# Chunked relative-bias broadcast on the sync queue, shorter vector-engine split lead, and later input transposes on the tensor engine

A Trainium2 kernel in raw Bass, reviewed for correctness before it was run.

## The reference

~~~python
import math
import jax, jax.numpy as jnp
from jax import lax
import numpy as np
D_MODEL = 2048
BATCH = 1
SEQ = 256
DEPTH = 2
HEAD_DIM = 64
BLOCK = 128
WINDOW = 128
A_HEADS = D_MODEL // HEAD_DIM
A_KV_HEADS = 4
A_GROUP = A_HEADS // A_KV_HEADS
A_Q_DIM = A_HEADS * HEAD_DIM
A_KV_DIM = A_KV_HEADS * HEAD_DIM
B_HEADS = D_MODEL // HEAD_DIM
B_DIM = B_HEADS * HEAD_DIM
REL_BUCKETS = 32
REL_MAX_DIST = 128
D_FF = 5632
CONV_WIDTH = 3
LN_EPS = 1e-5
ALPHA = (2 * DEPTH) ** 0.25
BETA = (8 * DEPTH) ** -0.25
SCALE = HEAD_DIM ** -0.5
N_A_LAYERS = (DEPTH + 1) // 2
N_B_LAYERS = DEPTH // 2
kernel_name = 'hybrid_swa_sink_fox_convffn_deepnorm'
def layer_norm(x, g, b):
    xf = x.astype(jnp.float32)
    mu = jnp.mean(xf, axis=-1, keepdims=True)
    xc = xf - mu
    var = jnp.mean(xc * xc, axis=-1, keepdims=True)
    y = xc * lax.rsqrt(var + LN_EPS)
    return (y * g.astype(jnp.float32) + b.astype(jnp.float32)).astype(x.dtype)
def t5_causal_bucket(dist):
    n = jnp.maximum(dist, 0)
    max_exact = REL_BUCKETS // 2
    nf = jnp.maximum(n, 1).astype(jnp.float32)
    large = max_exact + (jnp.log(nf / max_exact) / math.log(REL_MAX_DIST / max_exact)
                         * (REL_BUCKETS - max_exact)).astype(jnp.int32)
    large = jnp.minimum(large, REL_BUCKETS - 1)
    return jnp.where(n < max_exact, n, large)
def swa_sink_attention(x, w_qkv, w_o, sinks, rel_bias):
    B, S, _ = x.shape
    nb = S // BLOCK
    qkv = x @ w_qkv
    q = qkv[..., :A_Q_DIM].reshape(B, nb, BLOCK, A_KV_HEADS, A_GROUP, HEAD_DIM)
    k = qkv[..., A_Q_DIM:A_Q_DIM + A_KV_DIM].reshape(B, nb, BLOCK, A_KV_HEADS, HEAD_DIM)
    v = qkv[..., A_Q_DIM + A_KV_DIM:].reshape(B, nb, BLOCK, A_KV_HEADS, HEAD_DIM)
    def with_prev(t):
        prev = jnp.concatenate([jnp.zeros_like(t[:, :1]), t[:, :-1]], axis=1)
        return jnp.concatenate([prev, t], axis=2)
    kb, vb = with_prev(k), with_prev(v)
    s = jnp.einsum('bnqkgd,bnskd->bnkgqs', q, kb).astype(jnp.float32) * SCALE
    qi = jnp.arange(BLOCK)
    kj = jnp.arange(2 * BLOCK)
    dist = (BLOCK + qi)[:, None] - kj[None, :]
    bias = rel_bias.astype(jnp.float32)[t5_causal_bucket(dist)]
    bias = jnp.transpose(bias, (2, 0, 1)).reshape(A_KV_HEADS, A_GROUP, BLOCK, 2 * BLOCK)
    kpos = jnp.arange(nb)[:, None] * BLOCK + kj[None, :] - BLOCK
    mask = ((dist >= 0) & (dist < WINDOW))[None] & (kpos >= 0)[:, None, :]
    mask = mask[:, None, None]
    s = jnp.where(mask, s + bias, -jnp.inf)
    sink = sinks.astype(jnp.float32).reshape(A_KV_HEADS, A_GROUP, 1, 1)
    m = jnp.maximum(jnp.max(s, axis=-1, keepdims=True), sink)
    p = jnp.exp(s - m)
    p = p / (jnp.sum(p, axis=-1, keepdims=True) + jnp.exp(sink - m))
    o = jnp.einsum('bnkgqs,bnskd->bnqkgd', p.astype(v.dtype), vb).reshape(B, S, A_Q_DIM)
    return o @ w_o
def forgetting_attention(x, w_qkvf, f_bias, w_o):
    B, S, _ = x.shape
    nb = S // BLOCK
    proj = x @ w_qkvf
    q = proj[..., :B_DIM].reshape(B, S, B_HEADS, HEAD_DIM).transpose(0, 2, 1, 3)
    k = proj[..., B_DIM:2 * B_DIM].reshape(B, S, B_HEADS, HEAD_DIM).transpose(0, 2, 1, 3)
    v = proj[..., 2 * B_DIM:3 * B_DIM].reshape(B, S, B_HEADS, HEAD_DIM).transpose(0, 2, 1, 3)
    fz = proj[..., 3 * B_DIM:].astype(jnp.float32) + f_bias.astype(jnp.float32)
    cum = jnp.cumsum(jax.nn.log_sigmoid(fz), axis=1).transpose(0, 2, 1)
    kpos = jnp.arange(S)
    def block(i):
        start = i * BLOCK
        qb = lax.dynamic_slice_in_dim(q, start, BLOCK, axis=2)
        cb = lax.dynamic_slice_in_dim(cum, start, BLOCK, axis=2)
        s = (jnp.einsum('bhqd,bhkd->bhqk', qb, k).astype(jnp.float32) * SCALE
             + cb[..., :, None] - cum[:, :, None, :])
        qpos = start + jnp.arange(BLOCK)
        s = jnp.where(kpos[None, :] <= qpos[:, None], s, -jnp.inf)
        p = jax.nn.softmax(s, axis=-1)
        return jnp.einsum('bhqk,bhkd->bqhd', p.astype(v.dtype), v)
    o = lax.map(block, jnp.arange(nb))
    o = jnp.transpose(o, (1, 0, 2, 3, 4)).reshape(B, S, B_DIM)
    return o @ w_o
def conv_ffn(x, w_up, conv_w, conv_b, w_down):
    h = x @ w_up
    c = h.shape[-1]
    h = lax.conv_general_dilated(h, conv_w[:, None, :].astype(h.dtype), window_strides=(1,),
                                 padding=[(CONV_WIDTH - 1, 0)],
                                 dimension_numbers=('NWC', 'WIO', 'NWC'),
                                 feature_group_count=c) + conv_b
    g, u = h[..., :D_FF], h[..., D_FF:]
    return (jax.nn.silu(g) * u) @ w_down
def setup_inputs(seed: int = 0) -> dict:
    key = jax.random.key(seed)
    ks = jax.random.split(key, 20)
    nrm = jax.random.normal
    f32 = jnp.float32
    x = nrm(ks[0], (BATCH, SEQ, D_MODEL), f32)
    din = D_MODEL ** -0.5
    a_w_qkv = jnp.concatenate([
        nrm(ks[1], (N_A_LAYERS, D_MODEL, A_Q_DIM), f32) * din,
        nrm(ks[2], (N_A_LAYERS, D_MODEL, A_KV_DIM), f32) * din,
        nrm(ks[3], (N_A_LAYERS, D_MODEL, A_KV_DIM), f32) * (din * BETA)], axis=-1)
    a_w_o = nrm(ks[4], (N_A_LAYERS, A_Q_DIM, D_MODEL), f32) * (A_Q_DIM ** -0.5 * BETA)
    a_sinks = nrm(ks[5], (N_A_LAYERS, A_HEADS), f32) * 0.5
    rel_bias = nrm(ks[6], (REL_BUCKETS, A_HEADS), f32) * 0.5
    b_w_qkvf = jnp.concatenate([
        nrm(ks[7], (N_B_LAYERS, D_MODEL, B_DIM), f32) * din,
        nrm(ks[8], (N_B_LAYERS, D_MODEL, B_DIM), f32) * din,
        nrm(ks[9], (N_B_LAYERS, D_MODEL, B_DIM), f32) * (din * BETA),
        nrm(ks[10], (N_B_LAYERS, D_MODEL, B_HEADS), f32) * (din * 0.5)], axis=-1)
    b_f_bias = 3.0 + 0.5 * nrm(ks[11], (N_B_LAYERS, B_HEADS), f32)
    b_w_o = nrm(ks[12], (N_B_LAYERS, B_DIM, D_MODEL), f32) * (B_DIM ** -0.5 * BETA)
    ffn_w_up = nrm(ks[13], (DEPTH, D_MODEL, 2 * D_FF), f32) * (din * BETA)
    ffn_conv_w = nrm(ks[14], (DEPTH, CONV_WIDTH, 2 * D_FF), f32) * (CONV_WIDTH ** -0.5)
    ffn_conv_b = nrm(ks[15], (DEPTH, 2 * D_FF), f32) * 0.02
    ffn_w_down = nrm(ks[16], (DEPTH, D_FF, D_MODEL), f32) * (D_FF ** -0.5 * BETA)
    ln_g = 1.0 + 0.02 * nrm(ks[17], (DEPTH, 2, D_MODEL), f32)
    ln_b = 0.02 * nrm(ks[18], (DEPTH, 2, D_MODEL), f32)
    return {'x': x, 'a_w_qkv': a_w_qkv, 'a_w_o': a_w_o, 'a_sinks': a_sinks, 'rel_bias': rel_bias,
            'b_w_qkvf': b_w_qkvf, 'b_f_bias': b_f_bias, 'b_w_o': b_w_o,
            'ffn_w_up': ffn_w_up, 'ffn_conv_w': ffn_conv_w, 'ffn_conv_b': ffn_conv_b,
            'ffn_w_down': ffn_w_down, 'ln_g': ln_g, 'ln_b': ln_b}
def reference(x, a_w_qkv, a_w_o, a_sinks, rel_bias, b_w_qkvf, b_f_bias, b_w_o,
              ffn_w_up, ffn_conv_w, ffn_conv_b, ffn_w_down, ln_g, ln_b):
    for i in range(DEPTH):
        j = i // 2
        if i % 2 == 0:
            y = swa_sink_attention(x, a_w_qkv[j], a_w_o[j], a_sinks[j], rel_bias)
        else:
            y = forgetting_attention(x, b_w_qkvf[j], b_f_bias[j], b_w_o[j])
        x = layer_norm(ALPHA * x + y, ln_g[i, 0], ln_b[i, 0])
        y = conv_ffn(x, ffn_w_up[i], ffn_conv_w[i], ffn_conv_b[i], ffn_w_down[i])
        x = layer_norm(ALPHA * x + y, ln_g[i, 1], ln_b[i, 1])
    return x
_drawn_inputs = setup_inputs
def setup_inputs(seed=0):
    import zlib
    import numpy as np
    out = dict(_drawn_inputs(seed))
    spreads = {}
    factors = {'a_sinks': 30.76, 'rel_bias': 3.714, 'b_f_bias': 34.2, 'ffn_conv_b': 8.0}
    for name, (base, spread) in spreads.items():
        noise = np.random.default_rng([zlib.crc32(name.encode()), seed]).standard_normal(out[name].shape)
        drawn = base * np.exp(spread * noise) if base else spread * noise
        out[name] = __import__('jax').numpy.asarray(drawn.astype(out[name].dtype))
    for name, factor in factors.items():
        out[name] = (out[name] * factor).astype(out[name].dtype)
    return out
~~~

## The kernel before

This version passed the check below.

Parts that the change does not touch are left out, as marked.

~~~python
import math
from contextlib import ExitStack
import concourse.bass as bass
from concourse import mybir
FP32 = mybir.dt.float32
F32R = mybir.dt.float32r
ALU = mybir.AluOpType
ACT = mybir.ActivationFunctionType
P = 128
D = 2048
SEQ = 256
MT = SEQ // P
DEPTH = 2
HD = 64
HEADS = D // HD
KV_HEADS = 4
BUCKETS = 32
MAX_DIST = 128
D_FF = 5632
COLS = 512
KT = D // P
FT = D_FF // P
HG = 8
GROUPS = HEADS // HG
UP_PAIRS = D_FF // COLS
OUT_GROUPS = D // COLS
RING = 4
AHEAD = 3
ALPHA = (2 * DEPTH) ** 0.25
SCALE = HD ** -0.5
LN_EPS = 1e-5
GP_COLS = slice(3 * COLS, D)
MASKED = -3.0e38
SPAN = 3 * P
FIRST_STEP = 3
STEPS = HG + 3
KC = KT // 2
FC = FT // 2
CH_A_KV = 0
CH_A_Q = CH_A_KV + KC
CH_O = [CH_A_Q + GROUPS * KC]
CH_UP = [CH_O[0] + OUT_GROUPS * KC]
CH_DOWN = [CH_UP[0] + 2 * UP_PAIRS * KC]
CH_B = CH_DOWN[0] + OUT_GROUPS * FC
CH_O.append(CH_B + 3 * GROUPS * KC)
CH_UP.append(CH_O[1] + OUT_GROUPS * KC)
CH_DOWN.append(CH_UP[1] + 2 * UP_PAIRS * KC)
CH_END = CH_DOWN[1] + OUT_GROUPS * FC
TURN_A_KV = 0
TURN_A_QT = 2
TURN_A_Q = 0
TURN_O = [(TURN_A_QT + GROUPS, TURN_A_Q + GROUPS)]
TURN_UP = [tuple(t + 2 for t in TURN_O[0])]
TURN_DOWN = [tuple(t + 2 * UP_PAIRS for t in TURN_UP[0])]
TURN_B = tuple(t + 2 for t in TURN_DOWN[0])
# ... lines 56 to 58 left out
TT_A = 0
TT_UP = [TT_A + 1 + GROUPS]
TT_B = TT_UP[0] + 2 * UP_PAIRS
TT_UP.append(TT_B + 2 * GROUPS)
LATE = KT - KT // GROUPS
OUT_DONE = 2 * KT - KT // GROUPS
WOVEN_OUT = [(i, k) for ks in (range(LATE), range(LATE, KT)) for i in range(2) for k in ks]
# ... lines 66 to 83 left out
def trunk(nc, x, a_w_qkv, a_w_o, a_sinks, rel_bias, b_w_qkvf, b_f_bias, b_w_o,
          ffn_w_up, ffn_conv_w, ffn_conv_b, ffn_w_down, ln_g, ln_b, out):
    ctx = ExitStack()
    with ctx:
        def sb(name, shape, dt=FP32, where=ctx):
            return where.enter_context(nc.sbuf_tensor(name, shape, dt))
        def sem(name):
            return ctx.enter_context(nc.semaphore(name))
# ... lines 92 to 145 left out
        ps = ctx.enter_context(nc.psum_tensor("ps", [P, 8, COLS], FP32))
        S_BANK, O_BANK, PT_BANK, X_BANK = 4, 6, 7, 4
        rel_dram = nc.dram_tensor("rel_by_distance", (HEADS, P, SPAN), FP32).ap()
        cum_dram = nc.dram_tensor("minus_cumulated_decay", (HEADS, SEQ), FP32).ap()
# ... lines 150 to 153 left out
        low_ready = sem("low_ready")
        chunks_used = sem("chunks_used")
        acc_free = [sem("acc_free0"), sem("acc_free1")]
        tok_turned = sem("tok_turned")
# ... lines 158 to 163 left out
        xt_low = sem("xt_low")
        cols_free = sem("cols_free")
        scores_ready = sem("scores_ready")
        scores_used = sem("scores_used")
        probs_ready = sem("probs_ready")
        probsT_turned = sem("probsT_turned")
        probsT_ready = sem("probsT_ready")
        pv_done = sem("pv_done")
        o_ready = sem("o_ready")
        oT_turned = sem("oT_turned")
        oT_high = sem("oT_high")
        oT_low = sem("oT_low")
        bias_ready = sem("bias_ready")
        kv_ready = sem("kv_ready")
        conv_started = sem("conv_started")
        silu_done = sem("silu_done")
        prod_ready = sem("prod_ready")
        hid_high = sem("hid_high")
        hid_low = sem("hid_low")
        cw_ready = sem("cw_ready")
        var_ready = sem("var_ready")
        sd_ready = sem("sd_ready")
        norm_ready = sem("norm_ready")
        z0_ready = sem("z0_ready")
        z1_ready = sem("z1_ready")
# ... lines 189 to 203 left out
        out_done = sem("out_done")
        gp_in = sem("gp_in")
        dve_own = sem("dve_own")
        act_own = sem("act_own")
        gp_own = sem("gp_own")
        block = ctx.enter_context(nc.Block())
        def k_tiles(w):
            return w.rearrange("(k p) n -> p k n", p=P)
        def bank(s, m):
            return ps[:, 2 * s + m, :]
        @block.sync
        def _(sp):
            def load_input(i):
                sp.dma_start(res[:, :, i * COLS:(i + 1) * COLS],
                             x[0].rearrange("(m p) d -> p m d", p=P)[:, :, i * COLS:(i + 1) * COLS]).then_inc(res_in[i], 16)
            def load_chunk(w, col, b4, loc, c):
                if not (isinstance(b4, int) and 4 * b4 + loc < RING):
                    sp.wait_ge(low_ready, b4 * 4 + (loc - RING + 1))
                sp.dma_start(raw[:, loc % RING], w[:, 2 * c:2 * c + 2, bass.ds(col, COLS)]).then_inc(raw_in[loc % RING], 16)
            def load_group(w, col, b4, loc0, chunks):
                for c in range(chunks):
                    load_chunk(w, col, b4, loc0 + c, c)
            wa = k_tiles(a_w_qkv[0])
            wb = k_tiles(b_w_qkvf[0])
            for c in range(KC):
                if c < 4:
                    load_input(c)
                load_chunk(wa, D, CH_A_KV // 4, c, c)
            with sp.Fori(0, GROUPS) as n:
                load_group(wa, n * COLS, n * (KC // 4) + CH_A_Q // 4, 0, KC)
            for l in range(DEPTH):
                if l == 1:
                    with sp.Fori(0, GROUPS) as n:
                        for part in range(3):
                            load_group(wb, n * COLS + part * D, n * (3 * KC // 4) + CH_B // 4, part * KC, KC)
                wo = k_tiles((a_w_o if l == 0 else b_w_o)[0])
                for loc, (i, k) in enumerate(WOVEN_OUT[::2]):
                    load_chunk(wo, i * COLS, CH_O[l] // 4, loc, k // 2)
                for i in range(2, OUT_GROUPS):
                    load_group(wo, i * COLS, CH_O[l] // 4, i * KC, KC)
                wu = k_tiles(ffn_w_up[l])
                with sp.Fori(0, UP_PAIRS) as n:
                    for i in range(2):
                        load_group(wu, n * COLS + i * D_FF, n * (2 * KC // 4) + CH_UP[l] // 4, i * KC, KC)
                wd = k_tiles(ffn_w_down[l])
                with sp.Fori(0, OUT_GROUPS // 2) as n:
                    for i in range(2):
                        load_group(wd, n * (2 * COLS) + i * COLS, n * (2 * FC // 4) + CH_DOWN[l] // 4, i * FC, FC)
            ov = out[0].rearrange("(m p) d -> p m d", p=P)
            for i in (0, 1, 3, 2):
                if i < 3:
                    sp.wait_ge(fin_ready, 2 * i + 2)
                else:
                    sp.wait_ge(fin_gp, 2)
                sp.dma_start(ov[:, :, i * COLS:(i + 1) * COLS], res[:, :, i * COLS:(i + 1) * COLS]).then_inc(out_done, 16)
            sp.wait_ge(out_done, 64)
        @block.gpsimd
        def _(gp):
            own = Links(gp, gp_own)
            own.link(gp.memset(ident[:, :], 0.0))
            gp.affine_select(out=ident[:, :], in_=ident[:, :], compare_op=ALU.not_equal, fill=1.0, base=0,
                             pattern=[[-1, P]], channel_multiplier=1).then_inc(ident_ready, 1)
            gp.dma_start(sinks[:, 0, :], a_sinks[0:1, :].to_broadcast([P, HEADS])).then_inc(gp_in, 16)
            gp.dma_start(relT[:, :], rel_bias.rearrange("b h -> h b"), allow_slow_non_contiguous=True).then_inc(gp_in, 16)
            own.link(gp.memset(reld[:, :], MASKED))
            gp.wait_ge(gp_in, 32)
            own.link(gp.tensor_scalar(sinks[:, 1, :], sinks[:, 0, :], -1.0, None, ALU.mult))
            for b in range(BUCKETS):
                ds_ = [d for d in range(P) if bucket(d) == b]
                lo, n = 2 * P - 1 - ds_[-1], len(ds_)
                last = gp.tensor_copy(reld[:, lo:lo + n], relT[:, b:b + 1].to_broadcast([HEADS, n]))
            own.link(last)
            gp.wait_ge(chunks_used, 1)
            gp.dma_start(rel_dram, reld[:, :].unsqueeze(1).to_broadcast([HEADS, P, SPAN])).then_inc(gp_in, 16)
            gp.wait_ge(gp_in, 48)
            with gp.Fori(0, GROUPS) as n:
                own.enter(n, 0)
                gp.wait_ge(scores_used, n * HG)
                off = n * (HG * P * SPAN)
                for lo, hi, at in ((P, SPAN, P - 1), (0, P, 2 * P - 1)):
                    gp.dma_start(bias[:, :, lo:hi], bass.AP(rel_dram.tensor, off + at, [[SPAN - 1, P], [P * SPAN, HG], [1, hi - lo]])).then_inc(gp_in, 16)
                gp.wait_ge(probs_ready, n * HG)
                gp.tensor_copy(sinkc[:, :, :], sinks[:, :, bass.ds(n * HG, HG)])
                gp.wait_ge(acc_free[0], 2 * (TURN_A_KV + 2))
                gp.wait_ge(scores_ready, n * HG)
                gp.tensor_copy(kT[:, 0:1, :], kTall[:, bass.ds(n, 1), :]).then_inc(kv_ready, 1)
                gp.wait_ge(pv_done, n * HG)
                gp.tensor_copy(vv[:, :, 0:HD], vall[:, :, bass.ds(n * HD, HD)]).then_inc(kv_ready, 1)
                gp.wait_ge(gp_in, n * 32 + 80)
                gp.wait_ge(kv_ready, n * 2 + 2)
                gp.sem_inc(bias_ready, 1)
                own.leave(GROUPS)
            gp_loads = 48 + 32 * GROUPS
            def scale_residual(l, s, count, loads):
                row_g, row_b = ln_g[l, s:s + 1, :], ln_b[l, s:s + 1, :]
                for i in range(4):
                    cols = slice(i * COLS, (i + 1) * COLS)
                    gp.dma_start(lnp[:, 0, :], row_g[:, cols].to_broadcast([P, COLS])).then_inc(gp_in, 16)
                    gp.dma_start(lnp[:, 1, :], row_b[:, cols].to_broadcast([P, COLS])).then_inc(gp_in, 16)
                    loads += 32
                    gp.wait_ge(gp_in, loads)
                    gp.wait_ge(xt_turned, KC * (count + 1) + 2 * (i + 1))
                    for m in range(MT):
                        last = gp.tensor_tensor(res[:, m, cols], res[:, m, cols], lnp[:, 0, :], ALU.mult)
                    own.link(last)
# ... lines 309 to 313 left out
            def conv_weights(l):
                with gp.Fori(0, UP_PAIRS) as n:
                    for h in range(2):
                        gp.wait_ge(acc_free[h], n * 4 + 2 * TURN_UP[l][h])
# ... lines 318 to 320 left out
            conv_weights(0)
            gp.wait_ge(chunks_used, CH_B)
            gp.dma_start(wf[:, :, :], k_tiles(b_w_qkvf[0])[:, :, 3 * D:3 * D + HEADS]).then_inc(wf_in, 16)
            gp.dma_start(fbc[:, :], b_f_bias.rearrange("a h -> h a"), allow_slow_non_contiguous=True).then_inc(wf_in, 16)
            gp_loads = scale_residual(0, 1, 1, gp_loads)
            gp.wait_ge(cum_ready, 1)
            gp.dma_start(cum_dram, fs[8][:, :]).then_inc(gp_in, 16)
            gp_loads += 16
            gp.wait_ge(gp_in, gp_loads)
            gp.wait_ge(cumq_ready, 1)
            with gp.Fori(0, GROUPS) as n:
                own.enter(n, 2)
                gp.wait_ge(scores_used, n * HG + GROUPS * HG)
                off = n * (HG * SEQ)
                gp.dma_start(bias[:, :, P:SPAN], bass.AP(cum_dram.tensor, off, [[0, P], [SEQ, HG], [1, 2 * P]])).then_inc(gp_in, 16)
                gp.dma_start(bias[:, :, 0:P], bass.AP(cum_dram.tensor, off, [[0, P], [SEQ, HG], [1, P]])).then_inc(gp_in, 16)
                gp.wait_ge(gp_in, n * 32 + (gp_loads + 32))
                def add_query(a, m):
                    return gp.tensor_tensor(bias[:, :, a:a + P], bias[:, :, a:a + P],
# ... lines 340 to 349 left out
            gp_loads += 32 * GROUPS
            gp_loads = scale_residual(1, 0, 2, gp_loads)
            conv_weights(1)
            gp.wait_ge(chunks_used, CH_DOWN[1])
            for i, src in enumerate((ln_g, ln_b)):
                gp.dma_start(lnfull[:, i, :], src[1, 1:2, :].to_broadcast([P, D])).then_inc(full_in, 16)
            gp.wait_ge(full_in, 32)
            for m in range(MT):
                gp.wait_ge(z0_ready, 3 * KC + m + 1)
                own.link(gp.tensor_tensor(res[:, m, GP_COLS], res[:, m, GP_COLS], lnfull[:, 0, GP_COLS], ALU.mult))
                gp.tensor_tensor(res[:, m, GP_COLS], res[:, m, GP_COLS], lnfull[:, 1, GP_COLS], ALU.add).then_inc(fin_gp, 1)
        @block.scalar
        def _(act):
            def split(b4, loc):
                if isinstance(b4, int) and 4 * b4 + loc >= CH_END:
                    return
                act.wait_ge(raw_in[loc % RING], b4 * 16 + 16 * (loc // RING + 1))
                if not (isinstance(b4, int) and 4 * b4 + loc < RING):
                    act.wait_ge(chunks_used, b4 * 4 + (loc - RING + 1))
                act.activation(w_hi[:, loc % RING], raw[:, loc % RING], ACT.Copy).then_inc(high_ready, 1)
            def slots(b4, loc0, nk=KT):
                for k in range(nk):
                    yield k
                    if k % 2 == 0:
                        split(b4, loc0 + k // 2 + AHEAD)
            def split_run(b4, loc0, count):
                while loc0 % 4 and count:
                    split(b4, loc0)
                    loc0, count = loc0 + 1, count - 1
                if count >= 8:
                    with act.Fori(0, count // 4) as i:
                        for c in range(4):
                            split(i + (b4 + loc0 // 4), c)
                    loc0, count = loc0 + count // 4 * 4, count % 4
                for c in range(count):
                    split(b4, loc0 + c)
            def xt_evacuate(xi, l, s, g):
                if xi == 0:
                    act.wait_ge(xt_turned, g + 1)
                    src = ps[:, X_BANK + g % 4, :].rearrange("p (a t) -> p a t", a=2)
                else:
                    act.wait_ge(xt_full, KC * (xi - 1) + g + 1)
                    src = cg[:, 2 * (g % 2):2 * (g % 2) + 2, :]
                act.activation(xh[:, 2 * g:2 * g + 2, :], src, ACT.Copy).then_inc(xt_high, 1)
            def tok_copy(s, used, batch, scale=1.0):
                act.wait_ge(tok_turned, batch)
                act.wait_ge(chunks_used, used)
                act.activation(tok[:, 0, :], bank(s, 0), ACT.Copy, scale=scale).then_inc(acc_free[s], 1)
            def turned_copy(dst, s, batch):
# ... lines 399 to 440 left out
            def mixer_a():
# ... lines 442 to 445 left out
                for k in slots(CH_A_Q // 4, 0):
                    if k == 0:
                        act.wait_ge(chunks_used, CH_A_Q)
                        act.wait_ge(par_turned, 3)
                        act.activation(vall[:, 0, :], bank(0, 0)[:, KV_HEADS * HD:], ACT.Copy)
# ... lines 451 to 454 left out
                    if k == 2:
                        turned_copy(kTall, 0, TT_A)
                def turn(n, b4, nk=KT):
                    tok_copy(1, n * KC + CH_A_Q, n + TT_A, SCALE)
                    for k in slots(b4, 0, nk):
# ... lines 460 to 465 left out
            def mixer_b():
                def turn(n, b4, first=False, nk=KT):
                    if not first:
                        act.wait_ge(pv_done, n * HG + (GROUPS - 1) * HG)
                        act.wait_ge(chunks_used, n * (3 * KC) + CH_B)
                        act.activation(vv[:, 0, :], bank(0, 0), ACT.Copy).then_inc(acc_free[0], 1)
                    for k in slots(b4, 0, nk):
# ... lines 473 to 570 left out
        def _(dve):
            own = Links(dve, dve_own)
            def split(b4, loc):
                if isinstance(b4, int) and 4 * b4 + loc >= CH_END:
                    return
                dve.wait_ge(high_ready, b4 * 4 + (loc + 1))
                if not (isinstance(b4, int) and 4 * b4 + loc < RING):
                    dve.wait_ge(chunks_used, b4 * 4 + (loc - RING + 1))
                s = loc % RING
                dve.tensor_tensor(w_lo[:, s], raw[:, s], w_hi[:, s].bitcast(FP32), ALU.subtract).then_inc(low_ready, 1)
            def slots(b4, loc0, nk=KT):
                for k in range(nk):
                    yield k
                    if k % 2 == 0:
                        split(b4, loc0 + k // 2 + AHEAD)
            def split_run(b4, loc0, count):
                while loc0 % 4 and count:
                    split(b4, loc0)
                    loc0, count = loc0 + 1, count - 1
                if count >= 8:
                    with dve.Fori(0, count // 4) as i:
                        for c in range(4):
                            split(i + (b4 + loc0 // 4), c)
                    loc0, count = loc0 + count // 4 * 4, count % 4
                for c in range(count):
                    split(b4, loc0 + c)
            def xt_evacuate(xi, l, s, g):
                if xi == 0:
                    src = ps[:, X_BANK + g % 4, :].rearrange("p (a t) -> p a t", a=2)
                else:
                    src = cg[:, 2 * (g % 2):2 * (g % 2) + 2, :]
                high = xh[:, 2 * g:2 * g + 2, :].bitcast(FP32)
# ... lines 603 to 620 left out
            def tok_copy(s, used, batch, scale=None):
                dve.wait_ge(tok_turned, batch)
                dve.wait_ge(chunks_used, used)
                if scale is None:
                    dve.tensor_copy(tok[:, 1, :], bank(s, 1)).then_inc(acc_free[s], 1)
# ... lines 626 to 630 left out
            def attend(s, hc, group, sink):
# ... lines 632 to 646 left out
                if 0 <= j < HG:
                    dve.wait_ge(probsT_turned, hc + (j + 1))
                    if j >= 2:
                        dve.wait_ge(pv_done, hc + (j - 1))
                    dve.tensor_copy(probT[:, j % 2, :], ps[:, PT_BANK, 0:SPAN]).then_inc(probsT_ready, 1)
            def out_norm(q, hc, quads, sink):
                dve.wait_ge(probs_ready, hc + 4 * (q + 1))
# ... lines 654 to 660 left out
                dve.tensor_tensor(onorm[:, :, :].rearrange("p m (j d) -> p (m j) d", d=HD),
                                  ps[:, O_BANK, :].rearrange("p (g d) -> p g d", d=HD),
                                  rden[:, q, :].unsqueeze(2).to_broadcast([P, MT * 4, HD]), ALU.mult).then_inc(o_ready, 1)
            def out_low(q, quads, kt):
                dve.wait_ge(oT_high, quads + (q + 1))
# ... lines 666 to 679 left out
            def residual(s, turn, used, n, pieces):
                dve.wait_ge(chunks_used, used)
                if pieces:
                    dve.wait_ge(res_ready, pieces)
# ... lines 684 to 732 left out
            def mixer_a():
# ... lines 734 to 742 left out
                for k in slots(CH_A_Q // 4, 0):
                    if k == 0:
                        dve.wait_ge(chunks_used, CH_A_Q)
                        dve.wait_ge(par_turned, 3)
                        dve.tensor_copy(vall[:, 1, :], bank(0, 1)[:, KV_HEADS * HD:])
# ... lines 748 to 751 left out
                    if k == 2:
                        turned_copy(kTall, 0, TT_A)
                def turn(n, b4, nk=KT):
                    tok_copy(1, n * KC + CH_A_Q, n + TT_A, SCALE)
                    for k in slots(b4, 0, nk):
# ... lines 757 to 766 left out
            def decay(k):
# ... lines 768 to 790 left out
                if k == 13:
                    dve.wait_ge(cum_turned, 1)
                    dve.tensor_copy(cumq[:, :, :], ps[:, 7, 0:MT * HEADS].rearrange("p (m h) -> p m h", m=MT)).then_inc(cumq_ready, 1)
            def mixer_b():
                def turn(n, b4, first=False, nk=KT):
                    if not first:
                        dve.wait_ge(pv_done, n * HG + (GROUPS - 1) * HG)
                        dve.wait_ge(chunks_used, n * (3 * KC) + CH_B)
                        dve.tensor_copy(vv[:, 1, :], bank(0, 1)).then_inc(acc_free[0], 1)
                    for k in slots(b4, 0, nk):
# ... lines 801 to 852 left out
            def mlp(l):
                def turn(n, b4, first=False):
                    if not first:
                        up_copy(l, n - 1)
                    for k in slots(b4, 0):
                        if first:
                            xt_next(1 + 2 * l, l, 0, k)
                        else:
                            up_finish(k, l, n - 1)
                    tok_copy(0, n * (2 * KC) + (CH_UP[l] + KC), n * 2 + TT_UP[l])
                    for k in slots(b4, KC):
                        if k in (5, 7):
                            conv(cg, 0, l, n, k - 5)
                turn(0, CH_UP[l] // 4, first=True)
                with dve.Fori(0, UP_PAIRS - 1) as i:
                    own.enter(i, 4)
                    turn(i + 1, i * (2 * KC // 4) + (CH_UP[l] + 2 * KC) // 4)
                    own.leave(UP_PAIRS - 1)
                b4, (t0, t1) = CH_DOWN[l] // 4, TURN_DOWN[l]
                pieces = 4 if l == 0 else 12
                up_copy(l, UP_PAIRS - 1)
                for k in slots(b4, 0, KT):
                    up_finish(k, l, UP_PAIRS - 1)
                split_run(b4, KC + AHEAD, FC - KC)
                for n in range(1, OUT_GROUPS):
                    residual((n - 1) % 2, (t0, t1)[(n - 1) % 2] + (n - 1) // 2, CH_DOWN[l] + n * FC, n - 1, pieces)
                    split_run(b4, n * FC + AHEAD, FC - (AHEAD if l == DEPTH - 1 and n == OUT_GROUPS - 1 else 0))
                n = OUT_GROUPS
                return residual((n - 1) % 2, (t0, t1)[(n - 1) % 2] + (n - 1) // 2, CH_DOWN[l] + n * FC, n - 1, pieces)
            xt_evacuate(0, 0, 0, 0)
            split(0, 0)
            xt_evacuate(0, 0, 0, 1)
            for c in range(1, AHEAD):
                split(0, c)
            mixer_a()
            for l in range(DEPTH):
                if l == 1:
                    mixer_b()
                norm_and_first(1 + 2 * l, l, 0, out_projection(l))
                last = mlp(l)
                if l == 0:
                    norm_and_first(2, 0, 1, last)
            layer_norm(4, last)
            dve.wait_ge(full_in, 32)
            for i in range(3):
                cols = slice(i * COLS, (i + 1) * COLS)
                for m in range(MT):
                    last = dve.scalar_tensor_tensor(res[:, m, cols], res[:, m, cols], mv[:, m, 0:1], lnfull[:, 0, cols],
# ... lines 901 to 906 left out
        def _(pe):
            def product(s, k, nk, lh, ll, slot):
                for m in range(MT):
                    rows = slice(m * P, (m + 1) * P)
# ... lines 911 to 914 left out
                return last
            def group(s, turn, b4, loc0, lh=xh, ll=xl, nk=KT, before=None):
                pe.wait_ge(acc_free[s], 2 * turn)
                for k in range(nk):
                    loc = loc0 + k // 2
                    if k % 2 == 0:
                        if before:
                            before(k // 2)
                        pe.wait_ge(low_ready, b4 * 4 + (loc + 1))
                    last = product(s, k, nk, lh, ll, loc % RING)
                    if k % 2 == 1:
                        last.then_inc(chunks_used, 1)
                    yield k
            def xt_turn(xi, g):
                if xi == 0:
                    pe.wait_ge(res_in[g // 2], 16)
                else:
                    pe.wait_ge(z0_ready, KC * (xi - 1) + g + 1)
                    pe.wait_ge(z1_ready, KC * (xi - 1) + g + 1)
                for a in range(2):
                    k = 2 * g + a
                    for m in range(MT):
                        last = pe.transpose(ps[:, X_BANK + g % 4, a * SEQ + m * P:a * SEQ + (m + 1) * P],
                                            res[:, m, k * P:(k + 1) * P], ident[:, :])
                last.then_inc(xt_turned, 1)
            def x_ready(xi):
                def before(c):
                    if c == 0:
                        for g in range(4):
                            xt_turn(xi, g)
                    elif c + 3 < KC:
                        xt_turn(xi, c + 3)
                    pe.wait_ge(xt_low, KC * xi + c + 1)
                return before
            def turn_tok(s, turn, source_free, source_turns, n_tiles=4):
                pe.wait_ge(acc_free[source_free], source_turns)
                pe.wait_ge(acc_free[s], 2 * turn)
                for j in range(4):
                    for m in range(MT):
                        last = pe.transpose(ps[:, 2 * s + j // 2, (j % 2) * SEQ + m * P:(j % 2) * SEQ + (m + 1) * P],
                                            tok[:, m, j * P:(j + 1) * P], ident[:, :])
                last.then_inc(tok_turned, 1)
            def attend(s, hc, quads, shared, first_waits, value_waits):
                if s < HG:
                    if s == 0:
                        first_waits()
                    if s >= 2:
                        pe.wait_ge(scores_used, hc + (s - 1))
                    if s == 0:
                        pe.wait_ge(oT_low, quads)
                    rows = slice(HD * (s % 2), HD * (s % 2) + HD)
                    kt = 0 if shared else s // 2
                    o = ps[:, S_BANK + s % 2, :]
                    pe.matmul(o[:, 0:P], qT[rows, s // 2, 0:P], kT[rows, kt, 0:P], start=True, stop=True)
                    pe.matmul(o[:, P:SPAN], qT[rows, s // 2, P:SEQ], kT[rows, kt, :], start=True, stop=True).then_inc(scores_ready, 1)
                j = s - 2
                if 0 <= j < HG:
# ... lines 972 to 978 left out
                if 0 <= j < HG:
# ... lines 980 to 988 left out
                    pe.matmul(o[1], pt[:, P:2 * P], vv[:, 0, cols], start=True, stop=False)
                    pe.matmul(o[1], pt[:, 2 * P:SPAN], vv[:, 1, cols], start=False, stop=True).then_inc(pv_done, 1)
            def turn_out(q, quads):
                pe.wait_ge(o_ready, quads + (q + 1))
# ... lines 993 to 1005 left out
            def out_pair(l):
                for slot, (i, k) in enumerate(WOVEN_OUT):
# ... lines 1008 to 1010 left out
                    if slot == 0:
                        pe.wait_ge(oT_low, 2 * GROUPS * l + 2 * (GROUPS - 1))
                    if i == 0 and k in (LATE, LATE + 2):
                        pe.wait_ge(oT_low, 2 * GROUPS * l + 2 * (GROUPS - 1) + (k - LATE) // 2 + 1)
                    if slot % 2 == 0:
                        pe.wait_ge(low_ready, CH_O[l] + slot // 2 + 1)
                    last = product(s, k, KT, oh, ol, (slot // 2) % RING)
                    if slot % 2 == 1:
                        last.then_inc(chunks_used, 1)
                    yield slot
            def mixer_a():
                for k in group(0, TURN_A_KV, CH_A_KV // 4, 0, before=x_ready(0)):
                    if k == 5:
                        pe.wait_ge(par_in, 96)
                        rows = tok[:, :, :].rearrange("p m (a b) -> p (m a) b", b=P)
                        pe.transpose(ps[:, 2, 0:P], cu[:, 0, 0:P], ident[:, :]).then_inc(par_turned, 1)
                        for l in range(DEPTH):
                            if l == 1:
                                pe.wait_ge(par_ready, 1)
                            for w in range(4):
                                last = pe.transpose(ps[:, 2 + (1 + l) % 2, w * 2 * FT:(w + 1) * 2 * FT],
                                                    rows[0:2 * FT, 4 * l + w, :], ident[0:2 * FT, 0:2 * FT])
                            last.then_inc(par_turned, 1)
                pe.wait_ge(par_ready, 5)
                for k in group(1, TURN_A_Q, CH_A_Q // 4, 0):
                    if k == 1:
                        turn_tok(0, TURN_A_KV + 1, 0, 2 * (TURN_A_KV + 1))
                def woven(k, n):
# ... lines 1039 to 1043 left out
                    attention_slot(k, (n - 1) * HG, (n - 1) * 2, True, first_waits, lambda: pe.wait_ge(kv_ready, 2 * n))
                with pe.Fori(0, GROUPS - 1) as i:
                    for k in group(1, i + (TURN_A_Q + 1), i * (KC // 4) + (CH_A_Q + KC) // 4, 0):
                        woven(k, i + 1)
                for k in out_pair(0):
                    woven(k, GROUPS)
            def mixer_b():
                t0, t1 = TURN_B
                def woven(k, n):
                    def first_waits():
                        pe.wait_ge(acc_free[1], 2 * (n * 2 + t1))
                        pe.wait_ge(acc_free[0], 2 * (n * 3 - 1 + t0))
                    attention_slot(k, (n + (GROUPS - 1)) * HG, (n + (GROUPS - 1)) * 2, False, first_waits,
                                   lambda: pe.wait_ge(acc_free[0], 2 * (n * 3 + t0)))
                def turn(n, b4, first=False):
                    for k in group(0, n * 3 + t0, b4, 0, before=x_ready(2) if first else None):
                        if not first:
                            woven(k, n)
                    if first:
                        pe.wait_ge(wf_low, 1)
                        o = ps[0:HEADS, 6, 0:SEQ]
                        for k in range(KT):
                            pe.matmul(o, wf_lo[:, k, :], xh[:, k, :], start=(k == 0), stop=False)
                            pe.matmul(o, wf_hi[:, k, :], xl[:, k, :], start=False, stop=False)
                            last = pe.matmul(o, wf_hi[:, k, :], xh[:, k, :], start=False, stop=(k == KT - 1))
                        last.then_inc(fz_done, 1)
                    for k in group(1, n * 2 + t1, b4, KC):
                        if k == 1:
                            turn_tok(0, n * 3 + (t0 + 1), 0, 2 * (n * 3 + (t0 + 1)))
                        if first and k == 12:
                            pe.wait_ge(cum_ready, 1)
                            for m in range(MT):
                                last = pe.transpose(ps[:, 7, m * HEADS:(m + 1) * HEADS], fs[7][:, m * P:(m + 1) * P],
                                                    ident[0:HEADS, 0:HEADS])
                            last.then_inc(cum_turned, 1)
                    for k in group(0, n * 3 + (t0 + 2), b4, 2 * KC):
                        if k == 1:
                            turn_tok(1, n * 2 + (t1 + 1), 1, 2 * (n * 2 + (t1 + 1)))
                turn(0, CH_B // 4, first=True)
                with pe.Fori(0, GROUPS - 1) as i:
                    turn(i + 1, i * (3 * KC // 4) + (CH_B + 3 * KC) // 4)
                for k in out_pair(1):
                    woven(k, GROUPS)
            def out_projection(l):
                for i in range(2, OUT_GROUPS):
                    for k in group((i + 1) % 2, TURN_O[l][(i + 1) % 2] + 1, CH_O[l] // 4, i * KC, oh, ol):
                        pass
            def mlp(l):
                t0, t1 = TURN_UP[l]
                def turn(n, b4, first=False):
                    for k in group(0, n * 2 + t0, b4, 0, before=x_ready(1 + 2 * l) if first else None):
                        if k == 2 and not first:
                            turn_tok(1, n * 2 + (t1 - 1), 1, 2 * (n * 2 + (t1 - 1)))
                    for k in group(1, n * 2 + t1, b4, KC):
                        if k == 2:
                            turn_tok(0, n * 2 + (t0 + 1), 0, 2 * (n * 2 + (t0 + 1)))
                turn(0, CH_UP[l] // 4, first=True)
                with pe.Fori(0, UP_PAIRS - 1) as i:
                    turn(i + 1, i * (2 * KC // 4) + (CH_UP[l] + 2 * KC) // 4)
                last_turn = t1 + 2 * UP_PAIRS - 1
                turn_tok(1, last_turn, 1, 2 * last_turn)
                with pe.Fori(0, OUT_GROUPS // 2) as n:
                    for i in range(2):
                        for k in group(i, n + TURN_DOWN[l][i], n * (2 * FC // 4) + CH_DOWN[l] // 4, i * FC, hid_h, hid_l, FT,
                                       before=lambda c: pe.wait_ge(hid_low, UP_PAIRS * (l + 1) - (1 if c < FC - 2 else 0))
                                       if c in (0, FC - 2) else None):
                            pass
            pe.wait_ge(ident_ready, 1)
            mixer_a()
            for l in range(DEPTH):
                if l == 1:
                    mixer_b()
                out_projection(l)
                mlp(l)
_INS = ['x', 'a_w_qkv', 'a_w_o', 'a_sinks', 'rel_bias', 'b_w_qkvf', 'b_f_bias', 'b_w_o',
        'ffn_w_up', 'ffn_conv_w', 'ffn_conv_b', 'ffn_w_down', 'ln_g', 'ln_b']
_OUTS = [((1, 256, 2048), 'float32')]
def kernel(**inputs):
# ... lines 1122 to 1127 left out
    for name in _INS:
        a = _np.ascontiguousarray(inputs[name])
        arrays[f"in_{name}_dram"] = a
        args.append(nc.dram_tensor(f"in_{name}_dram", a.shape, _mybir.dt.from_np(a.dtype), kind="ExternalInput").ap())
    for i, (shape, dtype) in enumerate(_OUTS):
        dt = _mybir.dt.from_np(_np.dtype(dtype))
        args.append(nc.dram_tensor(f"out_{i}_dram", shape, dt, kind="ExternalOutput").ap())
# ... lines 1135 to 1139 left out
~~~

## The change

The change takes the large relative-bias replication off the GpSimd queue. The sync engine now issues it in four pieces of eight heads each, placed between weight loads, so that a group's bias expansion can start once its own piece is in DRAM. The vector engine computes the low halves of the weight chunks two chunks ahead instead of three, and the last split of each run comes before that slot's other work. The tensor engine transposes two input groups before the first product and the rest one at a time after the even products, so the first matmuls start sooner.

~~~diff
--- before.py
+++ after.py
@@ -25,8 +25,9 @@
 UP_PAIRS = D_FF // COLS
 OUT_GROUPS = D // COLS
 RING = 4
 AHEAD = 3
+LOW_AHEAD = 2
 ALPHA = (2 * DEPTH) ** 0.25
 SCALE = HD ** -0.5
 LN_EPS = 1e-5
 GP_COLS = slice(3 * COLS, D)
@@ -172,8 +173,10 @@
         o_ready = sem("o_ready")
         oT_turned = sem("oT_turned")
         oT_high = sem("oT_high")
         oT_low = sem("oT_low")
+        rel_built = sem("rel_built")
+        rel_out = sem("rel_out")
         bias_ready = sem("bias_ready")
         kv_ready = sem("kv_ready")
         conv_started = sem("conv_started")
         silu_done = sem("silu_done")
@@ -215,8 +218,13 @@
         def _(sp):
             def load_input(i):
                 sp.dma_start(res[:, :, i * COLS:(i + 1) * COLS],
                              x[0].rearrange("(m p) d -> p m d", p=P)[:, :, i * COLS:(i + 1) * COLS]).then_inc(res_in[i], 16)
+            def repeat_bias(n):
+                if n == 0:
+                    sp.wait_ge(rel_built, 1)
+                heads = slice(n * HG, (n + 1) * HG)
+                sp.dma_start(rel_dram[heads], reld[heads, :].unsqueeze(1).to_broadcast([HG, P, SPAN])).then_inc(rel_out, 16)
             def load_chunk(w, col, b4, loc, c):
                 if not (isinstance(b4, int) and 4 * b4 + loc < RING):
                     sp.wait_ge(low_ready, b4 * 4 + (loc - RING + 1))
                 sp.dma_start(raw[:, loc % RING], w[:, 2 * c:2 * c + 2, bass.ds(col, COLS)]).then_inc(raw_in[loc % RING], 16)
@@ -228,9 +236,16 @@
             for c in range(KC):
                 if c < 4:
                     load_input(c)
                 load_chunk(wa, D, CH_A_KV // 4, c, c)
-            with sp.Fori(0, GROUPS) as n:
+                if c == 3:
+                    repeat_bias(0)
+                if c == 7:
+                    repeat_bias(1)
+            for n in range(2):
+                load_group(wa, n * COLS, n * (KC // 4) + CH_A_Q // 4, 0, KC)
+                repeat_bias(n + 2)
+            with sp.Fori(2, GROUPS) as n:
                 load_group(wa, n * COLS, n * (KC // 4) + CH_A_Q // 4, 0, KC)
             for l in range(DEPTH):
                 if l == 1:
                     with sp.Fori(0, GROUPS) as n:
@@ -272,13 +287,12 @@
                 ds_ = [d for d in range(P) if bucket(d) == b]
                 lo, n = 2 * P - 1 - ds_[-1], len(ds_)
                 last = gp.tensor_copy(reld[:, lo:lo + n], relT[:, b:b + 1].to_broadcast([HEADS, n]))
             own.link(last)
-            gp.wait_ge(chunks_used, 1)
-            gp.dma_start(rel_dram, reld[:, :].unsqueeze(1).to_broadcast([HEADS, P, SPAN])).then_inc(gp_in, 16)
-            gp.wait_ge(gp_in, 48)
+            gp.sem_inc(rel_built, 1)
             with gp.Fori(0, GROUPS) as n:
                 own.enter(n, 0)
+                gp.wait_ge(rel_out, n * 16 + 16)
                 gp.wait_ge(scores_used, n * HG)
                 off = n * (HG * P * SPAN)
                 for lo, hi, at in ((P, SPAN, P - 1), (0, P, 2 * P - 1)):
                     gp.dma_start(bias[:, :, lo:hi], bass.AP(rel_dram.tensor, off + at, [[SPAN - 1, P], [P * SPAN, HG], [1, hi - lo]])).then_inc(gp_in, 16)
@@ -288,13 +302,13 @@
                 gp.wait_ge(scores_ready, n * HG)
                 gp.tensor_copy(kT[:, 0:1, :], kTall[:, bass.ds(n, 1), :]).then_inc(kv_ready, 1)
                 gp.wait_ge(pv_done, n * HG)
                 gp.tensor_copy(vv[:, :, 0:HD], vall[:, :, bass.ds(n * HD, HD)]).then_inc(kv_ready, 1)
-                gp.wait_ge(gp_in, n * 32 + 80)
+                gp.wait_ge(gp_in, n * 32 + 64)
                 gp.wait_ge(kv_ready, n * 2 + 2)
                 gp.sem_inc(bias_ready, 1)
                 own.leave(GROUPS)
-            gp_loads = 48 + 32 * GROUPS
+            gp_loads = 32 + 32 * GROUPS
             def scale_residual(l, s, count, loads):
                 row_g, row_b = ln_g[l, s:s + 1, :], ln_b[l, s:s + 1, :]
                 for i in range(4):
                     cols = slice(i * COLS, (i + 1) * COLS)
@@ -368,10 +382,12 @@
                     act.wait_ge(chunks_used, b4 * 4 + (loc - RING + 1))
                 act.activation(w_hi[:, loc % RING], raw[:, loc % RING], ACT.Copy).then_inc(high_ready, 1)
             def slots(b4, loc0, nk=KT):
                 for k in range(nk):
+                    if k == nk - 2:
+                        split(b4, loc0 + k // 2 + AHEAD)
                     yield k
-                    if k % 2 == 0:
+                    if k % 2 == 0 and k != nk - 2:
                         split(b4, loc0 + k // 2 + AHEAD)
             def split_run(b4, loc0, count):
                 while loc0 % 4 and count:
                     split(b4, loc0)
@@ -579,11 +595,13 @@
                 s = loc % RING
                 dve.tensor_tensor(w_lo[:, s], raw[:, s], w_hi[:, s].bitcast(FP32), ALU.subtract).then_inc(low_ready, 1)
             def slots(b4, loc0, nk=KT):
                 for k in range(nk):
+                    if k == nk - 2:
+                        split(b4, loc0 + k // 2 + LOW_AHEAD)
                     yield k
-                    if k % 2 == 0:
-                        split(b4, loc0 + k // 2 + AHEAD)
+                    if k % 2 == 0 and k != nk - 2:
+                        split(b4, loc0 + k // 2 + LOW_AHEAD)
             def split_run(b4, loc0, count):
                 while loc0 % 4 and count:
                     split(b4, loc0)
                     loc0, count = loc0 + 1, count - 1
@@ -872,18 +890,18 @@
                 pieces = 4 if l == 0 else 12
                 up_copy(l, UP_PAIRS - 1)
                 for k in slots(b4, 0, KT):
                     up_finish(k, l, UP_PAIRS - 1)
-                split_run(b4, KC + AHEAD, FC - KC)
+                split_run(b4, KC + LOW_AHEAD, FC - KC)
                 for n in range(1, OUT_GROUPS):
                     residual((n - 1) % 2, (t0, t1)[(n - 1) % 2] + (n - 1) // 2, CH_DOWN[l] + n * FC, n - 1, pieces)
-                    split_run(b4, n * FC + AHEAD, FC - (AHEAD if l == DEPTH - 1 and n == OUT_GROUPS - 1 else 0))
+                    split_run(b4, n * FC + LOW_AHEAD, FC - (LOW_AHEAD if l == DEPTH - 1 and n == OUT_GROUPS - 1 else 0))
                 n = OUT_GROUPS
                 return residual((n - 1) % 2, (t0, t1)[(n - 1) % 2] + (n - 1) // 2, CH_DOWN[l] + n * FC, n - 1, pieces)
             xt_evacuate(0, 0, 0, 0)
             split(0, 0)
             xt_evacuate(0, 0, 0, 1)
-            for c in range(1, AHEAD):
+            for c in range(1, LOW_AHEAD):
                 split(0, c)
             mixer_a()
             for l in range(DEPTH):
                 if l == 1:
@@ -939,14 +957,15 @@
                 last.then_inc(xt_turned, 1)
             def x_ready(xi):
                 def before(c):
                     if c == 0:
-                        for g in range(4):
-                            xt_turn(xi, g)
-                    elif c + 3 < KC:
-                        xt_turn(xi, c + 3)
+                        xt_turn(xi, 0)
+                        xt_turn(xi, 1)
                     pe.wait_ge(xt_low, KC * xi + c + 1)
                 return before
+            def x_next(xi, k):
+                if k % 2 == 0 and k // 2 + 2 < KC:
+                    xt_turn(xi, k // 2 + 2)
             def turn_tok(s, turn, source_free, source_turns, n_tiles=4):
                 pe.wait_ge(acc_free[source_free], source_turns)
                 pe.wait_ge(acc_free[s], 2 * turn)
                 for j in range(4):
@@ -1019,8 +1038,9 @@
                         last.then_inc(chunks_used, 1)
                     yield slot
             def mixer_a():
                 for k in group(0, TURN_A_KV, CH_A_KV // 4, 0, before=x_ready(0)):
+                    x_next(0, k)
                     if k == 5:
                         pe.wait_ge(par_in, 96)
                         rows = tok[:, :, :].rearrange("p m (a b) -> p (m a) b", b=P)
                         pe.transpose(ps[:, 2, 0:P], cu[:, 0, 0:P], ident[:, :]).then_inc(par_turned, 1)
@@ -1056,9 +1076,11 @@
                     attention_slot(k, (n + (GROUPS - 1)) * HG, (n + (GROUPS - 1)) * 2, False, first_waits,
                                    lambda: pe.wait_ge(acc_free[0], 2 * (n * 3 + t0)))
                 def turn(n, b4, first=False):
                     for k in group(0, n * 3 + t0, b4, 0, before=x_ready(2) if first else None):
-                        if not first:
+                        if first:
+                            x_next(2, k)
+                        else:
                             woven(k, n)
                     if first:
                         pe.wait_ge(wf_low, 1)
                         o = ps[0:HEADS, 6, 0:SEQ]
@@ -1091,9 +1113,11 @@
             def mlp(l):
                 t0, t1 = TURN_UP[l]
                 def turn(n, b4, first=False):
                     for k in group(0, n * 2 + t0, b4, 0, before=x_ready(1 + 2 * l) if first else None):
-                        if k == 2 and not first:
+                        if first:
+                            x_next(1 + 2 * l, k)
+                        elif k == 2:
                             turn_tok(1, n * 2 + (t1 - 1), 1, 2 * (n * 2 + (t1 - 1)))
                     for k in group(1, n * 2 + t1, b4, KC):
                         if k == 2:
                             turn_tok(0, n * 2 + (t0 + 1), 0, 2 * (n * 2 + (t0 + 1)))
~~~

## The check

The check is the build for the chip, then a run in the instruction-level simulator with its race detector on. The run must end, and the outputs must be finite and agree with the reference within bounds. The ways it can end:

A. it passes
B. a data race: two accesses to the same memory (SBUF, PSUM or DRAM) that nothing orders, a PSUM bank conflict among them
C. a semaphore race: a wait that different increments can meet, or an increment or clear that is not ordered with a wait and can change what the wait sees
D. deadlock or hang: instructions wait on each other for ever, whether the build finds the cycle, the simulator stops, or the run times out
E. NaN or inf turns up in an output or on the way
F. wrong values: finite, but they differ from the reference by more than the check allows
G. a read of memory that was never written or still holds another tile's data, or an access out of bounds
H. the build refuses the kernel: no space, an operand or instruction that the hardware rules do not allow, or a check of the builder such as low-precision accumulation
I. the chip stops the program with an error

## The review, before the run

**Bias pieces through `rel_out` (least trusted).** `repeat_bias(n)` issues four DMAs from the sync queue, each with `.then_inc(rel_out, 16)`. GpSimd consumes them with `gp.wait_ge(rel_out, n * 16 + 16)`, at thresholds 16, 32, 48 and 64.

Between `repeat_bias(0)` (after c == 3) and `repeat_bias(1)` (after c == 7), the sync engine waits only on `low_ready` 1 to 4. Those values come from the vector engine's splits, which do not depend on `rel_out`. Nothing makes piece 1 wait for piece 0 to land, or for GpSimd to pass its wait at 16. Pieces 2 and 3 are likewise gated only by weight-chunk progress.

So two DMAs can be in flight on one semaphore with a partial wait on it. The Trainium skill's DMA page says that completion is not FIFO per issuing engine. It also says that a wait for 16·(k+1) can be met by the next DMA's increments, and asks for one semaphore per in-flight slot.

The rest of the kernel keeps that rule. The four input loads use `res_in[i]` and the ring uses `raw_in[loc % RING]`. `gp_in` is always waited to its full issued count, and `out_done` is waited only at 64. `rel_out` is the one exception.

**Table visibility.** The last table copy goes through `own.link(last)`, then `gp.sem_inc(rel_built, 1)`, and the sync engine waits on it before piece 0. Safe if `link` waits at once, as its other uses imply.

**DRAM ranges.** Within one head the largest index read is 127 + 127·383 + 255 = 49023, below P·SPAN = 49152. The same maximum holds for the second slice. Group n reads only its own eight heads, so it does not overlap another piece being written.

**`gp_in` counts.** There are 32 before the loop and 32 per trip, so `n * 32 + 64` and `gp_loads = 32 + 32 * GROUPS` are right.

**Vector split sequence.** Chunks 0 and 1 come first, then `k // 2 + 2` gives 2 to 9, and the next group starts at 10. In the down projection, slots reach KC+1. `split_run(b4, KC + LOW_AHEAD, FC - KC)` then covers KC+2 to FC+1, and later runs continue from there. The last run stops at CH_END-1. Contiguous in the lines shown.

**Ring progress.** The tensor engine needs chunk loc0+c at k = 2c, and the vector engine has split it after slot 2c-4. The scalar engine's early split at k = 14 needs 7 chunks used, so product 13. The sync load for it needs the low half of loc0+6, done at slot 8. No cycle is visible.

**Transposes.** Groups 0 and 1 come first, then group k//2+2 after each even k, up to group 7 at k = 10. Group g reuses the bank of g-4 after waiting for `xt_low` of g-2, so the bank is free.

**Second doubt: parameter transposes at k == 5.** The tensor engine blocks there on `par_ready` ≥ 1. Group 5 used to be transposed before product 4 and now comes after product 6. If the vector engine makes its first parameter copy only after evacuating group 5 (a copy placed after slot 6's evacuation or later), the two engines wait for each other. That slot is not in the lines shown. A copy at slot 5 is safe.

**Other checks.** `Fori(2, GROUPS)` keeps the chunk numbering. The eight-partition broadcast source makes 1024 runs of 1536 bytes, far below descriptor limits. The arithmetic is unchanged. `reld` is now read later, which matters only if its space is shared with something used in the first mixer.

Chances: A 19, B 5, C 53, D 18, E 1, F 2, G 1, H 1, I 0.

Forecast: C.

## The result

The version failed with a semaphore race.

~~~text
SemaphoreRace: Pool (I-1587) waits for semaphore $134 rel_out >= 16, which can be met by SP (I-61) (incremented it to 16) and also by SP (I-70) (incremented it to 32): on hardware the wait may pass after either.
~~~

## The repair

A later version passed the same check. Against the failing version:

~~~diff
--- before.py
+++ after.py
@@ -216,18 +216,20 @@
             return ps[:, 2 * s + m, :]
         @block.sync
         def _(sp):
             def load_input(i):
                 sp.dma_start(res[:, :, i * COLS:(i + 1) * COLS],
                              x[0].rearrange("(m p) d -> p m d", p=P)[:, :, i * COLS:(i + 1) * COLS]).then_inc(res_in[i], 16)
             def repeat_bias(n):
                 if n == 0:
                     sp.wait_ge(rel_built, 1)
+                else:
+                    sp.wait_ge(rel_out, 16 * n)
                 heads = slice(n * HG, (n + 1) * HG)
                 sp.dma_start(rel_dram[heads], reld[heads, :].unsqueeze(1).to_broadcast([HG, P, SPAN])).then_inc(rel_out, 16)
             def load_chunk(w, col, b4, loc, c):
                 if not (isinstance(b4, int) and 4 * b4 + loc < RING):
                     sp.wait_ge(low_ready, b4 * 4 + (loc - RING + 1))
                 sp.dma_start(raw[:, loc % RING], w[:, 2 * c:2 * c + 2, bass.ds(col, COLS)]).then_inc(raw_in[loc % RING], 16)
             def load_group(w, col, b4, loc0, chunks):
                 for c in range(chunks):
                     load_chunk(w, col, b4, loc0 + c, c)
@@ -1034,19 +1036,19 @@
                     if slot % 2 == 0:
                         pe.wait_ge(low_ready, CH_O[l] + slot // 2 + 1)
                     last = product(s, k, KT, oh, ol, (slot // 2) % RING)
                     if slot % 2 == 1:
                         last.then_inc(chunks_used, 1)
                     yield slot
             def mixer_a():
                 for k in group(0, TURN_A_KV, CH_A_KV // 4, 0, before=x_ready(0)):
                     x_next(0, k)
-                    if k == 5:
+                    if k == 7:
                         pe.wait_ge(par_in, 96)
                         rows = tok[:, :, :].rearrange("p m (a b) -> p (m a) b", b=P)
                         pe.transpose(ps[:, 2, 0:P], cu[:, 0, 0:P], ident[:, :]).then_inc(par_turned, 1)
                         for l in range(DEPTH):
                             if l == 1:
                                 pe.wait_ge(par_ready, 1)
                             for w in range(4):
                                 last = pe.transpose(ps[:, 2 + (1 + l) % 2, w * 2 * FT:(w + 1) * 2 * FT],
                                                     rows[0:2 * FT, 4 * l + w, :], ident[0:2 * FT, 0:2 * FT])
~~~

## Which parts matter

Each of these was run through the same check:

- only the part of the repair at lines 225 to 225 (from `heads = slice(n * HG, (n + 1) * HG)`) of the failing version: deadlocked ("DeadlockException: Deadlock detected! / simulate(): machine quiescent with 15 timeline(s) still parked — deadlock: /   core 0 I-1611: parked on SemWait { wait: SyncWait { sync_type: semaphore, id: 112, ant_name: Some("acc_free0"), wait_mode: sem_ge_imm, wait_value: Some(4), wait_reg: None }, receive_overhead_ns: 8 }")
- only the part of the repair at lines 1043 to 1043 (from `if k == 5:`) of the failing version: failed with a semaphore race, as before

## Why

**The reported race.** `repeat_bias(n)` is called four times. Each call issues one DMA on the sync queue with `.then_inc(rel_out, 16)`, so the full totals are 16, 32, 48 and 64. GpSimd waits `gp.wait_ge(rel_out, n * 16 + 16)`. A threshold of 16 belongs to trip n = 0, so Pool (I-1587) is waiting for the first piece there. SP (I-61) and SP (I-70), which bring the count to 16 and 32, are the first and second pieces in issue order.

Between those two pieces the sync engine issues chunks 4 to 7. Their only waits are `low_ready` at 1 to 4, and none of these depends on the first bias piece having landed. The second DMA can therefore start adding to `rel_out` while the first is unfinished. A value of 16 may then hold increments from both, which fits the message: the wait can be met by either DMA.

**What removes it.** The repair adds `sp.wait_ge(rel_out, 16 * n)` for n > 0. Piece n is issued only once pieces 0 to n-1 are complete. The count can reach 16·(n+1) only when piece n has finished. This is a real ordering and does not merely quiet the checker. GpSimd's own wait needed no change. With only the `k == 7` edit, the race was reported as before, so that edit plays no part here.

**A second fault behind the first.** With only the new wait, the program deadlocked. The parked instruction printed waits for `acc_free0` at 4. Among the lines shown this fits GpSimd's `gp.wait_ge(acc_free[0], 2 * (TURN_A_KV + 2))`, which is 4. GpSimd is a victim there. That count needs the KV group to finish on the tensor engine, then the token copies and the turned copies.

The other part of the repair moves the parameter transposes from `k == 5` to `k == 7`. The whole repair passes, so this move removes the deadlock. The counts point to the reason:

- Before the change, `xt_turn(xi, c + 3)` ran ahead of product 2c, so groups 0 to 5 had been transposed when k == 5 was reached.
- After the change, `x_next` transposes group k//2+2 after each even product, so only groups 0 to 4 have been transposed at k == 5. Group 5 comes after product 6.
- At k == 7 groups 0 to 5 have been transposed again, as in the version that passed.

In code order the tensor engine, at k == 5, reaches `pe.wait_ge(par_ready, 1)`, and only later `x_next(0, 6)`, which transposes group 5. Evacuating group 5 needs `act.wait_ge(xt_turned, g + 1)`, which is 6. If the producer of `par_ready` places its increment after that evacuation, the tensor engine waits for the producer. The producer then waits, directly or through the scalar engine's copy, for a transpose that the tensor engine has not reached.

The lines that increment `par_ready` are left out, so this placement is inferred. Chunk supply does not explain the deadlock in the lines shown: the scalar split schedule is unchanged up to slot 13, the vector engine asks for no more used chunks than before at any of those slots, and chunks 0 to 2, which products 0 to 5 use, are split by the end of its slot 0.

**Not involved.** The repair leaves `LOW_AHEAD`, the reordered `slots`, the `gp_in` counts and `Fori(2, GROUPS)` as they were, and it passes.

**Not settled.** The failing version was not run past the race, so its own deadlock was not observed directly. The new wait cannot be part of the cycle in the lines shown: piece 0 depends on `rel_built`, which GpSimd raises before its loop. One semaphore per piece would also separate the increments (not run).

## On a chip

Yes: the Trainium skill's DMA page says that a later DMA's early engine completions can fill the count of an earlier one on a shared semaphore, so GpSimd could start reading `rel_dram` before its piece had landed and expand stale bias. If the instruction carries the eight heads as its slowest dimension, the same page's rule gives eight engines per piece and eight increments at once on issue, which makes this easier. The hidden wait cycle would hang a chip too; that rests on the code order and the partial run, not on a chip run.

## The review in hindsight

The forecast and the cause were right. The deciding step was to list what the sync engine waits for between `repeat_bias(0)` and `repeat_bias(1)`, find only `low_ready` 1 to 4, and then compare `rel_out` with `res_in[i]`, `raw_in[loc % RING]` and `gp_in`, which all avoid partial waits on DMAs in flight together.

The second doubt was also right. "Group 5 used to be transposed before product 4 and now comes after product 6" is the count that best fits the deadlock that appeared once the race was repaired, and moving the block the doubt named cleared it. The review stated it as conditional on a slot in lines left out above, which is as far as the printed code goes. No real flaw.

## What to carry to other kernels

When one DMA is cut into several on one semaphore, check that each is issued only after the earlier ones have completed, or that the consumer waits only for the full issued total. While several are in flight, a wait for a part of the total can be met by a later DMA's increments. When producer work is moved later in an engine's order, recount what has been produced at every blocking wait that stays in place. A first error can hide a second fault, so keep tracing after finding one.
